# A change to a kernel

A Trainium2 kernel in raw Bass. Each change is traced through the code before it is run; then its result is given, and at the end why.

## The inputs

From the reference program:

~~~python
D_MODEL = 1024
BATCH = 1
SEQ = 256
DEPTH = 2
N_A = DEPTH // 2
N_B = DEPTH - N_A
CONV_W = 3
HEAD_DIM = 64
N_HEADS = D_MODEL // HEAD_DIM
N_KV_HEADS = 4
GROUP = N_HEADS // N_KV_HEADS
WINDOW = 128
BLOCK = 128
ROT_DIM = HEAD_DIM // 4
ROPE_THETA = 500000.0
D_FF = ((8 * D_MODEL // 3 + 255) // 256) * 256
EPS = 1e-6
NEG = -1e30
DEPTH_2 = 1
MLA_HEADS = 8
Q_LORA_RANK = 256
KV_LORA_RANK = 128
QK_NOPE_DIM = 64
QK_ROPE_DIM = 32
V_HEAD_DIM = 64
MLA_SCALE = (QK_NOPE_DIM + QK_ROPE_DIM) ** -0.5
Q_BLOCK = 128
RET_HEADS = 8
RET_HEAD_DIM = 64
RET_CHUNK = 128
D_MIX = MLA_HEADS * V_HEAD_DIM + RET_HEADS * RET_HEAD_DIM
D_FF_2 = 2816
ROPE_THETA_2 = 10000.0
IN_SIZES = (Q_LORA_RANK, KV_LORA_RANK, QK_ROPE_DIM,
            RET_HEADS * RET_HEAD_DIM, RET_HEADS * RET_HEAD_DIM,
            RET_HEADS * RET_HEAD_DIM, RET_HEADS * RET_HEAD_DIM)
D_IN = sum(IN_SIZES)
SPLIT_POINTS = tuple(int(s) for s in np.cumsum(IN_SIZES)[:-1])
_drawn_inputs = setup_inputs
def setup_inputs(seed=0):
    out = dict(first_inputs(seed))
    for name, value in second_inputs(seed + 1).items():
        if name != "x":
            out[name + "_2"] = value
    return out
def setup_inputs(seed=0):
    import zlib
    import numpy as np
    out = dict(_drawn_inputs(seed))
    spreads = {}
    factors = {'b_sinks': 4.022,
     'ffn1_norm_2': 8.0,
     'mix_norm_2': 7.213,
     'q_norm_2': 8.0,
     'kv_norm_2': 8.0,
     'ffn2_norm_2': 23.341}
    for name, (base, spread) in spreads.items():
        noise = np.random.default_rng([zlib.crc32(name.encode()), seed]).standard_normal(out[name].shape)
        drawn = base * np.exp(spread * noise) if base else spread * noise
        out[name] = __import__('jax').numpy.asarray(drawn.astype(out[name].dtype))
    for name, factor in factors.items():
        out[name] = (out[name] * factor).astype(out[name].dtype)
    return out
~~~

## The kernel

This version passes the check below. Parts that the changes do not touch are left out, as marked.

~~~python
import math
from contextlib import ExitStack
import numpy as np
import concourse.bass as bass
from concourse import mybir
F32 = mybir.dt.float32
F32R = mybir.dt.float32r
BF16 = mybir.dt.bfloat16
I32 = mybir.dt.int32
ALU = mybir.AluOpType
ACT = mybir.ActivationFunctionType
AX = mybir.AxisListType
P = 128
D = 1024
# ... lines 15 to 26 left out
CHUNK = 1024
RING = 12
RAW = 4
EARLY = 4
class Phase:
    def __init__(self, mixer, index, first_chunk, first_block):
        self.mixer, self.index = mixer, index
        self.nb, self.cols, self.kd = (8, 384, 1) if mixer else (11, 512, 2)
# ... lines 35 to 57 left out
GAIN_LAT = 64
CONV = 67
FEATS = CONV + 24
C_ID, C_FEATS = 0, 128
C_ROPE = C_FEATS + FEATS
C_MASK = C_ROPE + 32
C_INV = C_MASK + 2 * P
C_REL = C_INV + 32
C_HALF = C_REL + 4 * P
CONSTS = C_HALF + 2
T_SINK, T_DECAY, TAB = 0, 16, 32
def head_at(i, p):
    return (2 * (i // 4) + p) * 4 + i % 4
FILL = {("D", 1): 6, ("T", 1): 7, ("Y10", 2): 8, ("T", 2): 9}
FIRST_BEFORE_TURN = 5
TABLES_AFTER = 24
WARM_UPS = 11
SETS = 6
def heads_of(n):
    a, b = n // 3, n % 3
    return (0, a, 0, 4, 1) if b == 0 else (1, a, 2 * (b - 1), 2, 2)
def exps_until(n, p):
    return 2 * sum(heads_of(i)[3] for i in range(n)) + (p + 1) * heads_of(n)[3]
def columns(n, p):
    t, a, first, count, _ = heads_of(n)
    return slice(8 * a + 4 * p + first, 8 * a + 4 * p + first + count)
def walk_prep(step, t, phase):
    step("turn", t, phase)
    step("parts", t, phase)
def refill(step, freed, n=None):
    for _ in range(len(freed) if n is None else min(n, len(freed))):
        step("R", freed.pop(0), 1, 0)
def walk_block_step(ph, s, shift, step, freed, open_end=None):
    def fill(name):
        if ph.mixer and (name, s) in FILL:
            step("fill", FILL[name, s], 1)
    if not (ph.mixer and s == 0):
# ... lines 95 to 100 stand in the diff
        refill(step, freed, 1)
        step("join", 1, ph.index - 1)
        refill(step, freed, 2)
        return
    if s == 1 and open_end:
        walk_prep(step, 1, ph.index)
    if s == 2:
        step("T", 1, 0, shift)
        fill("Y10")
        if ph.mixer:
            step("Y", 1, 0, shift)
    if s == 0 and not ph.mixer:
        walk_prep(step, 1, ph.index)
    if s >= 1:
        step("D", 0, s - 1, shift)
    fill("D")
    if not (ph.mixer and s == 0):
        step("T", 0, s, shift)
    refill(step, freed)
    fill("T")
    if ph.mixer and s:
        step("Y", 0, s, shift)
    if ph.mixer and s == 1:
        step("parts", 1, ph.index)
    elif s >= 1:
        walk_follower(ph, s - 1, shift, step, freed)
def walk_second_follower(ph, shift, step, freed):
    step("G", 1, 1, shift)
    step("fill", 10, 1)
    step("D", 1, 0, shift)
    step("T", 1, 1, shift)
# ... lines 132 to 146 stand in the diff
    if not first:
        step("D", 1, b - 1, shift)
    if ph.mixer and b == ph.nb - 2:
        step("R", g + early, 1, shift)
        freed += [*range(g + early + 1, g + ph.cg), ph.d_chunk(b - 1)]
    elif ph.mixer:
        step("R", g + early, ph.cg - early, shift)
    if not first:
        step("T", 1, b, shift)
    if not first and not last and not (ph.mixer and b == ph.nb - 2):
        step("R", ph.d_chunk(b - 1), ph.kd, shift)
    if ph.mixer and not first:
        step("Y", 1, b, shift)
def walk_last_follower(ph, step, freed):
    b = ph.nb - 1
    g = ph.g_chunk(b)
    early = 0 if ph.mixer else 2
    step("R", g, early, 0)
    step("G", 1, b, 0)
    step("turn", 0, ph.index + 1)
    step("D", 1, b - 1, 0)
    step("parts", 0, ph.index + 1)
    freed += [*range(g + early, g + ph.cg), *range(ph.d_chunk(b - 1), ph.d_chunk(b - 1) + ph.kd)]
    step("T", 1, b, 0)
    if ph.mixer:
        step("Y", 1, b, 0)
    refill(step, freed, 2 if ph.mixer else 3)
def last_product(ph, step, freed):
    step("D", 1, ph.nb - 1, 0)
    step("tail", 1, ph.index)
    freed += range(ph.d_chunk(ph.nb - 1), ph.d_chunk(ph.nb - 1) + ph.kd)
def walk_phase(eng, ph, step, trips, freed, open_end=None):
    per = RING // (ph.cg + ph.kd)
    start = 3 if trips else ph.nb
    for s in range(start):
        walk_block_step(ph, s, 0, step, freed, open_end)
    if trips:
        with eng.Fori(0, trips) as turn:
            for s in range(start, start + per):
                walk_block_step(ph, s, turn, step, freed)
        for s in range(start + per * trips, ph.nb):
            walk_block_step(ph, s, 0, step, freed)
    last = ph.nb - 1
    if ph is FFN4:
        walk_follower(ph, last, 0, step, freed)
        step("D", 0, last, 0)
        step("D", 1, last, 0)
        step("finish",)
        return
    step("D", 0, last, 0)
    step("tail", 0, ph.index)
    step("join", 0, ph.index)
    walk_last_follower(ph, step, freed)
def walk_attention(step, freed, open_end):
    def project(j, t, c):
        step("proj", j, t, c)
        if t == 1:
            freed.append(B_FIRST + 4 * j + c)
    def projects(j, t, cs=range(4)):
        for c in cs:
            project(j, t, c)
    def output(t, kt):
        step("O", t, kt)
        if t == 1:
            freed.append(B_WO + kt)
    project(0, 0, 0)
    open_end()
    step("second", 0)
    projects(0, 0, range(1, 4))
    step("join", 1, FFN1.index)
    project(1, 0, 0)
# ... lines 218 to 226 stand in the diff
    step("exp_table",)
    projects(1, 1, range(3))
    step("QKT", 0, 0)
    project(1, 1, 3)
    step("S", 0)
    refill(step, freed, 1)
    step("E", 0)
    step("rope", 1, 0)
    project(2, 0, 0)
    project(2, 0, 1)
    step("QKT", 1, 0)
    project(2, 0, 2)
    project(2, 0, 3)
    step("rope", 0, 1)
    step("N", 0)
# ... lines 242 to 253 stand in the diff
    step("S", 2)
    step("E", 2)
# ... lines 256 to 269 stand in the diff
    output(0, 0)
    output(0, 1)
    step("N", 3)
    step("QKT", 1, 1)
    output(0, 2)
    refill(step, freed, 1)
    step("PT", 3, 0)
    step("PT", 3, 1)
    step("S", 4)
    step("PV", 3)
    step("AT", 0, 1)
    step("E", 4)
    for kt in range(3, 6):
        output(0, kt)
    step("N", 4)
    refill(step, freed, 2)
    step("PT", 4, 0)
    step("PT", 4, 1)
    step("S", 5)
    step("E", 5)
    step("PV", 4)
    for kt in range(6, 8):
        output(0, kt)
    output(1, 0)
    step("N", 5)
    refill(step, freed, 2)
    step("PT", 5, 0)
    step("PT", 5, 1)
    step("tail", 0, B_INDEX)
    output(1, 1)
    step("PV", 5)
    step("AT", 1, 1)
    output(1, 2)
    output(1, 3)
    step("join", 0, B_INDEX)
    output(1, 4)
    refill(step, freed, 1)
    walk_prep(step, 0, B_INDEX + 1)
    for kt in range(5, 7):
        output(1, kt)
    refill(step, freed, 4)
def walk_latent(step, freed, open_end):
# ... lines 312 to 315 left out
    def projects(i, t, cs=range(4)):
        for c in cs:
            project(i, t, c)
            if t == 1 and len(freed) > 1:
                refill(step, freed, 1)
# ... lines 321 to 327 left out
    refill(step, freed, 1)
    projects(0, 0, range(1, 4))
    walk_prep(step, 1, C_INDEX)
    refill(step, freed)
# ... lines 332 to 334 left out
    refill(step, freed)
# ... lines 336 to 353 left out
    refill(step, freed, 1)
# ... lines 355 to 357 left out
    for v in range(1, 8):
        step("MN", v - 1)
        step("MS", v)
        refill(step, freed, v % 2)
# ... lines 362 to 382 left out
    refill(step, freed, 1)
# ... lines 384 to 389 left out
    refill(step, freed, 1)
# ... lines 391 to 396 left out
    refill(step, freed, 1)
# ... lines 398 to 402 left out
    refill(step, freed, 1)
# ... lines 404 to 412 left out
    step("GNout", 0)
    refill(step, freed, 1)
    output(1, 0)
    step("GNout", 1)
    refill(step, freed, 1)
    output(1, 1)
    step("GT", 0)
    step("RY", 0)
    output(1, 2)
    step("RL", 0)
    step("GT", 1)
    step("RY", 1)
    output(1, 3)
    step("RL", 1)
    refill(step, freed, 4)
    for kt in range(4, 8):
        output(0, kt)
    step("tail", 0, C_INDEX)
    step("join", 0, C_INDEX)
    for kt in range(4, 6):
        output(1, kt)
    refill(step, freed, 1)
    walk_prep(step, 0, C_INDEX + 1)
    for kt in range(6, 8):
        output(1, kt)
    step("tail", 1, C_INDEX)
    step("join", 1, C_INDEX)
    refill(step, freed, 2)
def walk(eng, step):
    freed = []
    step("start",)
    step("turn", 0, 0)
    step("first", 0, 0, FIRST_BEFORE_TURN)
    step("parts", 0, 0)
    step("turn", 1, 0)
    step("first", 0, FIRST_BEFORE_TURN, KT)
    step("fill", 0, 1)
# ... lines 450 to 458 stand in the diff
    def end_of(ph):
        last_product(ph, lambda *a: step(*a, ph=ph), freed)
    def end_of_attention():
        step("O", 1, KT - 1)
        freed.append(B_WO + KT - 1)
        step("tail", 1, B_INDEX)
    walk_phase(eng, FFN1, lambda *a: step(*a, ph=FFN1), 4, freed, lambda: end_of(MIX))
    walk_attention(lambda *a: step(*a, ph=None), freed, lambda: end_of(FFN1))
    walk_phase(eng, FFN2, lambda *a: step(*a, ph=FFN2), 4, freed, end_of_attention)
    walk_phase(eng, FFN3, lambda *a: step(*a, ph=FFN3), 4, freed, lambda: end_of(FFN2))
    walk_latent(lambda *a: step(*a, ph=None), freed, lambda: end_of(FFN3))
    walk_phase(eng, FFN4, lambda *a: step(*a, ph=FFN4), 3, freed)
def two_pi_parts():
    parts, rest = [], 2 * math.pi
    for _ in range(5):
        unit = 2.0 ** (math.floor(math.log2(rest)) - 6)
        parts.append(math.floor(rest / unit) * unit)
        rest -= parts[-1]
    return parts
def build(nc, x_in, stream, consts_in, table_in, pos_in, posts_in, out):
    with ExitStack() as ctx:
        def sem(name):
            return ctx.enter_context(nc.semaphore(name))
        def rows2(name):
            return [sem(f"{name}{t}") for t in range(2)]
        at = [(nc.sbuf_base + 63) // 64 * 64]
        def place(name, shape, dt, offset=None):
            size = int(np.prod(shape[1:])) * (2 if dt == BF16 else 4)
            if offset is None:
                offset = at[0]
                at[0] += (size + 63) // 64 * 64
            assert offset + size <= nc.sbuf_usable_end, (name, offset + size)
            return nc.alloc_sbuf_tensor_at(name, shape, dt, offset=offset)
        raw = place("raw", [P, RAW * CHUNK], F32)
        w_high_at = at[0]
        w_high = place("w_high", [P, RING * CHUNK], F32R)
        w_low = place("w_low", [P, RING * CHUNK], F32R)
# ... lines 496 to 519 left out
        hg = [place(f"hg{t}", [P, D], F32) for t in range(2)]
# ... lines 521 to 526 left out
        early = place("early", [P, EARLY * CHUNK], F32)
# ... lines 528 to 559 left out
        mpT_at = at[0]
        mpT = [place(f"mpT{i}", [P, 4 * P], F32) for i in range(2)]
        sd = [place(f"sd{i}", [P, 2, 2, SEQ], F32, p_at + i * 4096) for i in range(2)]
        yo = [place(f"yo{t}", [P, 512], F32, p_at + 2048 * t) for t in range(2)]
        ttmp = [place(f"ttmp{i}", [P, 8, RHALF], F32, (p_at + 2048, p_at + 3072, mpT_at + 2048, mpT_at + 3072)[i]) for i in range(4)]
        dm_at = [mq_at + 1536 * i for i in range(4)] + [mkT_at + 1536 * i for i in range(4)]
        dm = [place(f"dm{i}", [P, 3 * P], F32, dm_at[i]) for i in range(8)]
        dtmp = [place(f"dtmp{i}", [P, P], F32) for i in range(2)]
        ident = consts[:, C_ID:C_ID + P]
        feats = consts[:, C_FEATS:C_ROPE]
        rope1 = consts[:, C_ROPE:C_ROPE + 32].rearrange("p (t c f) -> p t c f", t=2, c=2)
        mask = consts[:, C_MASK:C_MASK + SEQ]
        inv_freq = consts[:, C_INV:C_INV + 32]
        rel = consts[:, C_REL:C_HALF]
        half_mean = consts[:, C_HALF:CONSTS]
        ss = [stat[:, 50 + 2 * t:52 + 2 * t] for t in range(2)]
        ms = [stat[:, 2 + t:3 + t] for t in range(2)]
        rr = [stat[:, 4 + t:5 + t] for t in range(2)]
        pss = [stat[:, 54 + 2 * t:56 + 2 * t] for t in range(2)]
        ss_end = stat[:, 58:59]
        pms = [stat[:, 8 + t:9 + t] for t in range(2)]
        prr = [stat[:, 10 + t:11 + t] for t in range(2)]
        lss = [stat[:, 12 + 2 * t:14 + 2 * t] for t in range(2)]
        lms = [stat[:, 16 + 2 * t:18 + 2 * t] for t in range(2)]
        lrr = [stat[:, 20 + 2 * t:22 + 2 * t] for t in range(2)]
        half_neg = stat[:, 24:32]
        one_neg = stat[:, 32:48]
        pos_f = stat[:, 48:50]
        ang, kang, tang, cang, cosT, sinT = (trig[:, i, :] for i in range(6))
        cos2 = cosT.rearrange("p (t f) -> p t f", t=2)
        sin2 = sinT.rearrange("p (t f) -> p t f", t=2)
        lg_r2, lg_ax, lg_e, lg_s, lg_z, lg_p, lg = (decay_t[:, i, :] for i in range(7))
        pD = [ctx.enter_context(nc.psum_tensor(f"pD{t}", [P, D], F32)) for t in range(2)]
        pG = [ctx.enter_context(nc.psum_tensor(f"pG{t}", [P, 512], F32)) for t in range(2)]
        pT = [ctx.enter_context(nc.psum_tensor(f"pT{t}", [P, 512], F32)) for t in range(2)]
        w_loaded = [sem(f"w_loaded{i}") for i in range(RAW)]
        early_loaded = [sem(f"early_loaded{i}") for i in range(EARLY)]
        w_high_done = sem("w_high_done")
# ... lines 598 to 604 stand in the diff
        out_by_pool, out_by_act, out_by_dve, out_stored = sem("out_by_pool"), sem("out_by_act"), sem("out_by_dve"), sem("out_stored")
        d_quarter, end_m, end_r, end_w = sem("d_quarter"), sem("end_m"), sem("end_r"), sem("end_w")
        h_ready, ss_ready, r_ready = (rows2(n) for n in ("h_ready", "ss_ready", "r_ready"))
        pss_ready, pr_ready = (rows2(n) for n in ("pss_ready", "pr_ready"))
        hT_psum, hg_ready, xh_ready, xT_ready = (rows2(n) for n in ("hT_psum", "hg_ready", "xh_ready", "xT_ready"))
        g_done0, d_done0 = sem("g_done0"), sem("d_done0")
        d_half = rows2("d_half")
        gate_ready, act_ready, actT_psum = (rows2(n) for n in ("gate_ready", "act_ready", "actT_psum"))
        cuT_ready, conv_done, ah_ready, aT_ready = (rows2(n) for n in ("cuT_ready", "conv_done", "ah_ready", "aT_ready"))
        halo_zero = sem("halo_zero")
        q_done0 = sem("q_done0")
        qkv_ready, rope_done, qkT_psum = rows2("qkv_ready"), sem("rope_done"), rows2("qkT_psum")
        kqT_act, kqT_dve = rows2("kqT_act"), rows2("kqT_dve")
        s_done, sm_ready, p_ready, pn_ready = sem("s_done"), sem("sm_ready"), sem("p_ready"), sem("pn_ready")
        sink_set = sem("sink_set")
        pT_psum, pT_ready, pv_done = sem("pT_psum"), sem("pT_ready"), sem("pv_done")
        aoh_ready, aoT_ready = (rows2(n) for n in ("aoh_ready", "aoT_ready"))
        x_done0, u_done0 = sem("x_done0"), sem("u_done0")
        x_out, lat_ss, lr_ready = rows2("x_out"), sem("lat_ss"), sem("lr_ready")
        latT_psum, latf_ready, lath_ready, latT_ready = (sem(n) for n in ("latT_psum", "latf_ready", "lath_ready", "latT_ready"))
        u_out, mqk_ready, mT_psum = rows2("u_out"), rows2("mqk_ready"), sem("mT_psum")
        mqT_ready, mkT_ready = rows2("mqT_ready"), rows2("mkT_ready")
        ms_psum, mmax_ready, mp_ready = sem("ms_psum"), sem("mmax_ready"), sem("mp_ready")
        mpT_psum, mpT_ready, mpv_done = sem("mpT_psum"), sem("mpT_ready"), sem("mpv_done")
        mn_ready, vm_ready, vc_ready = sem("mn_ready"), sem("vm_ready"), sem("vc_ready")
        rrope_done = rows2("rrope_done")
        rT_psum, rqT_ready, rkT_ready = sem("rT_psum"), sem("rqT_ready"), sem("rkT_ready")
        dm_exp, dm_ready = sem("dm_exp"), sem("dm_ready")
        rs_psum, sd_ready, rpv_done = sem("rs_psum"), sem("sd_ready"), sem("rpv_done")
        rgate, silu_ready = sem("rgate"), sem("silu_ready")
        gn_var, gn_r, gs_ready = sem("gn_var"), sem("gn_r"), sem("gs_ready")
        sq_ready, var_psum, ros_ready, yo_ready = sem("sq_ready"), sem("var_psum"), sem("ros_ready"), sem("yo_ready")
        catT_psum, cath_ready, catT_ready = (rows2(n) for n in ("catT_psum", "cath_ready", "catT_ready"))
        trig_ready, sincos_ready = sem("trig_ready"), sem("sincos_ready")
        pool_chain, ve_chain = sem("pool_chain"), sem("ve_chain")
        ax_ready, e_ready, lg_ready = sem("ax_ready"), sem("e_ready"), sem("lg_ready")
        def slot(c):
            return c % RING * CHUNK
        def raw_of(c):
            if RAW <= c < RAW + EARLY:
                return early[:, (c - RAW) * CHUNK:(c - RAW + 1) * CHUNK]
# ... lines 646 to 662 left out
        def pv_bank(t, a):
            return pG[t][:] if a else pD[t][:, 0:512]
# ... lines 665 to 680 left out
        def _(sp):
# ... lines 682 to 705 left out
            for ready, t, half in ((out_by_pool, 0, 0), (out_by_act, 0, 1), (out_by_dve, 1, 1)):
                sp.wait_ge(ready, 1)
                sp.dma_start(out_half(t, half), hg[t][:, 512 * half:512 * half + 512]).then_inc(out_stored, 16)
            sp.wait_ge(out_stored, 64)
        @block.gpsimd
        def _(pool):
# ... lines 712 to 780 left out
            def rope(t, part, ph):
# ... lines 782 to 787 left out
                co, si = (rope1[:, t, i, :].unsqueeze(1).broadcast_to([P, n, ROT_HALF]) for i in range(2))
# ... lines 789 to 796 left out
            def S(n, ph):
                for p in range(2):
# ... lines 799 to 803 left out
                    pool.tensor_copy(unit(sm, n, p, 1)[:, :, P * keys:P * keys + 1],
                                     table[:, T_SINK:T_SINK + 16][:, columns(n, p)].unsqueeze(2)).then_inc(sink_set, 1)
# ... lines 806 to 810 left out
            def VC(t, ph):
                pool.wait_ge(vm_ready, t + 1)
                z = rv[t][:].rearrange("p (a f) -> p a f", f=HD)
                pool.tensor_tensor(z, z, gn[t][:, 0, :].unsqueeze(2).broadcast_to([P, RET_HEADS, HD]), ALU.subtract).then_inc(vc_ready, 1)
# ... lines 815 to 821 left out
            def finish(ph):
# ... lines 823 to 825 left out
                pool.tensor_scalar(hg[0][:, 0:512], hg[0][:, 0:512], rr[0], None, ALU.mult).then_inc(out_by_pool, 1)
# ... lines 827 to 829 left out
            in_loop = ("G", "D", "T", "Y", "R")
            def step(name, *args, ph=None):
                if name in steps:
                    steps[name](*args, ph)
            walk(NoLoop(), lambda name, *a, ph=None: None if name in in_loop else step(name, *a, ph=ph))
        @block.scalar
        def _(sc):
# ... lines 837 to 845 left out
            def refill(first, n, shift, ph):
                for c in range(first + RING, first + RING + n):
                    if c < N_CHUNKS:
                        split_high(c + shift * RING, c, shift)
# ... lines 850 to 854 left out
            def fill(first, n, ph):
# ... lines 856 to 865 left out
            def high_parts(t, high, n):
                for half in range(2):
                    sc.wait_ge(hg_ready[t], n + half + 1)
                    sc.activation(high[t][:, 4 * half:4 * half + 4, :].rearrange("p k r -> p (k r)"),
                                  hg[t][:, 512 * half:512 * half + 512], ACT.Copy).then_inc(xh_ready[t], 1)
# ... lines 871 to 878 left out
            def second(t, ph):
                high_parts(t, x2h, xT_base(B_INDEX) + 2)
            def scaled(t, cols):
                return sc.activation(hg[t][:, cols], hg[t][:, cols], ACT.Copy, scale=rr[t])
            def finish(ph):
# ... lines 884 to 896 left out
                sc.dma_start(out_half(1, 0), hg[1][:, left]).then_inc(out_stored, 16)
# ... lines 898 to 904 left out
            def G(t, b, shift, ph):
# ... lines 906 to 908 left out
                elif ph.mixer and b == 0:
                    sc.wait_ge(first_done1, 1)
# ... lines 911 to 914 left out
                sc.activation(gate[t][:], pG[t][:, 0:256], ACT.Copy if ph.mixer else ACT.Silu,
                              scale=rr[t]).then_inc(gate_ready[t], 1)
            def T(t, b, shift, ph):
                n = ph.first_block + b + 1 + shift * (RING // (ph.cg + ph.kd))
                sc.wait_ge(actT_psum[t], n)
                if ph.mixer:
# ... lines 921 to 929 left out
                    sc.activation(yT[t][:], cv[b % 3][:, P * t:P * t + P], ACT.Copy,
                                  scale=feats[:, CONV + 3 * b:CONV + 3 * b + 1]).then_inc(cuT_ready[t], 1)
# ... lines 932 to 940 left out
            def proj(j, t, c, ph):
                if c == 3:
# ... lines 943 to 945 left out
                    src = pG[t][:] if j == 2 else pD[t][:, 512 * j:512 * j + 512]
# ... lines 947 to 992 left out
            def U(t, ph):
# ... lines 994 to 999 left out
                for half in range(2):
                    sc.activation(mq[:, 4 * half:4 * half + 4, :], (pG, pT)[half][0][:, 0:384].rearrange("p (a f) -> p a f", a=4),
                                  ACT.Copy, scale=lrr[t][:, 0:1]).then_inc(u_out[t], 1)
                sc.activation(mk[:, :, 0:NOPE], pG[1][:].rearrange("p (a f) -> p a f", a=8), ACT.Copy,
                              scale=lrr[t][:, 1:2]).then_inc(u_out[t], 1)
                sc.activation(mv[t][:], pT[1][:], ACT.Copy, scale=lrr[t][:, 1:2]).then_inc(u_out[t], 1)
            def MT(t, ph):
                sc.wait_ge(mT_psum, 2 * t + 1)
                for half in range(2):
                    sc.activation(mqT[:, 4 * half:4 * half + 4, P * t:P * (t + 1)],
                                  (pG, pT)[half][0][0:QK, :].rearrange("p (a r) -> p a r", a=4), ACT.Copy).then_inc(mqT_ready[t], 1)
            def ME(v, ph):
# ... lines 1012 to 1017 left out
                for x in range(2):
                    hd = 2 * j + x
                    sc.activation(mp[v % 2][:, x, :], pG[v % 2][:, SEQ * x:SEQ * (x + 1)], ACT.Exp, bias=negm[t][:, hd:hd + 1],
# ... lines 1021 to 1026 left out
            def RT(t, ph):
                sc.wait_ge(rT_psum, 2 * t + 1)
                sc.activation(rqT[:, :, P * t:P * (t + 1)], pG[0][:].rearrange("p (a r) -> p a r", a=4),
# ... lines 1030 to 1053 left out
                sc.activation(xTh[t][:, 0:4, :].rearrange("p k r -> p (k r)"), pD[t][:, 512:1024], ACT.Copy).then_inc(cath_ready[t], 1)
            def SQ(part, ph):
                if part == 0:
                    sc.wait_ge(mpv_done, 8)
                sc.wait_ge(rpv_done, 2 * part + 2)
                sc.activation(sq[part][:], pT[part][:], ACT.Square).then_inc(sq_ready, 1)
                sc.activation(roS[:, 2 * part:2 * part + 2, :].rearrange("p i r -> p (i r)"), pT[part][:], ACT.Copy).then_inc(ros_ready, 1)
            def RY(t, ph):
                sc.wait_ge(yo_ready, t + 1)
                sc.activation(xTh[t][:, 4:8, :].rearrange("p k r -> p (k r)"), yo[t][:], ACT.Copy).then_inc(cath_ready[t], 1)
            steps = dict(start=start, exp_table=exp_table, fill=fill, R=refill, turn=turn, parts=parts, second=second, finish=finish,
                         tail=tail, G=G, T=T, Y=Y, proj=proj, QKT=QKT, E=E, PT=PT, AT=AT, X=X, LAT=LAT, U=U, MT=MT, ME=ME, MPT=MPT, RT=RT, decay=decay, gate=gate_r, silu=silu, MAT=MAT, SQ=SQ, RY=RY)
            walk(sc, lambda name, *a, ph=None: steps[name](*a, ph) if name in steps else None)
        @block.vector
        def _(ve):
            links = [0]
            def chain(ins):
                links[0] += 1
                return ins.then_inc(ve_chain, 1)
            def joined():
                ve.wait_ge(ve_chain, links[0])
            def split_low(c, static):
                ve.wait_ge(w_high_done, c + 1)
                ve.tensor_tensor(w_low[:, slot(static):slot(static) + CHUNK], raw_of(static),
                                 w_high[:, slot(static):slot(static) + CHUNK].bitcast(F32), ALU.subtract).then_inc(w_split, 1)
            def refill(first, n, shift, ph):
                for c in range(first + RING, first + RING + n):
                    if c < N_CHUNKS:
                        split_low(c + shift * RING, c)
            def start(ph):
                ve.memset(warm[:], 0.0).then_inc(warm_ready, 1)
                ve.wait_ge(ident_loaded, 16)
            def sinks():
                ve.wait_ge(tables_loaded, 48)
                chain(ve.tensor_scalar(nsink[:], table[:, T_SINK:T_SINK + 16], -1.0, None, ALU.mult))
            def fill(first, n, ph):
                for c in range(first, first + n):
                    split_low(c, c)
# ... lines 1092 to 1097 stand in the diff
                                     ALU.mult).then_inc(hg_ready[t], 1)
            def low_parts(t, high, low, n):
                for half in range(2):
                    ve.wait_ge(xh_ready[t], n + half + 1)
                    ve.tensor_tensor(low[t][:, 4 * half:4 * half + 4, :].rearrange("p k r -> p (k r)"),
                                     hg[t][:, 512 * half:512 * half + 512],
                                     high[t][:, 4 * half:4 * half + 4, :].rearrange("p k r -> p (k r)").bitcast(F32),
                                     ALU.subtract).then_inc(xT_ready[t], 1)
            def turn(t, p, ph):
                if p == 1 and t == 0:
                    sinks()
                gained(t, GAIN[p], 2 * p)
            def parts(t, p, ph):
                low_parts(t, xTh, xTl, xT_base(p))
            def second(t, ph):
                ve.wait_ge(xT_ready[t], xT_base(B_INDEX) + 2)
                gained(t, GAIN["q"], 2 * B_INDEX)
                low_parts(t, x2h, x2l, xT_base(B_INDEX) + 2)
            def finish(ph):
                k = FFN4.index
                left, right, fourth = slice(0, 512), slice(512, 1024), slice(768, 1024)
                def added(t, cols, branch):
                    return ve.scalar_tensor_tensor(h[t][:, cols], branch, 0.5, h[t][:, cols],
                                                   ALU.mult, ALU.add).then_inc(h_ready[t], 1)
                def weighted(t, cols):
                    return ve.tensor_tensor(hg[t][:, cols], h[t][:, cols], post[:, cols], ALU.mult)
                ve.wait_ge(post_loaded, 16 * (POST_NORMS + 1))
                for half, cols in enumerate((left, right)):
                    branch_done(ve, 0, k, half)
                    added(0, cols, pD[0][:, cols])
                    ve.wait_ge(h_ready[0], 2 * k + half + 1)
                    chain(weighted(0, cols))
                joined()
                ve.wait_ge(ss_ready[0], 2 * (LAST + 1))
                ve.tensor_scalar(ms[0], ss[0][:, 0:1], ss[0][:, 1:2], EPS, ALU.add, ALU.add).then_inc(end_m, 1)
                branch_done(ve, 1, k, 0)
                added(1, left, pD[1][:, left])
                ve.wait_ge(d_quarter, 1)
# ... lines 1136 to 1148 left out
                ve.scalar_tensor_tensor(hg[1][:, right], h[1][:, right], rr[1], post[:, right],
                                        ALU.mult, ALU.mult).then_inc(out_by_dve, 1)
            def tail(t, k, ph):
                if k < POST_NORMS:
                    ve.wait_ge(post_loaded, 16 * (k + 1))
                    for half in range(2):
                        cols = slice(512 * half, 512 * half + 512)
                        ve.wait_ge(pss_ready[t], 2 * k + half + 1)
                        chain(ve.tensor_tensor(hg[t][:, cols], pD[t][:, cols], post[:, cols], ALU.mult))
            def join(t, k, ph):
# ... lines 1159 to 1161 left out
                for half in range(2):
# ... lines 1163 to 1165 left out
                    branch, factor = (hg, prr[t]) if k < POST_NORMS else (pD, 1.0 if k == C_INDEX else 0.5)
                    ve.scalar_tensor_tensor(h[t][:, cols], branch[t][:, cols], factor, h[t][:, cols],
                                            ALU.mult, ALU.add).then_inc(h_ready[t], 1)
            def G(t, b, shift, ph):
                n = ph.first_block + b + 1 + shift * (RING // (ph.cg + ph.kd))
                ve.wait_ge(gate_ready[t], n)
                if ph.mixer:
                    ve.scalar_tensor_tensor(act[t][:, 0:P], pG[t][:, 256:384], rr[t], gate[t][:, P:2 * P],
                                            ALU.mult, ALU.mult).then_inc(act_ready[t], 1)
                else:
                    ve.scalar_tensor_tensor(act[t][:], pG[t][:, 256:512], rr[t], gate[t][:],
                                            ALU.mult, ALU.mult).then_inc(act_ready[t], 1)
            def T(t, b, shift, ph):
                n = ph.first_block + b + 1 + shift * (RING // (ph.cg + ph.kd))
                if ph.mixer:
                    ve.wait_ge(cuT_ready[t], 2 * (b + 1))
                    taps = [feats[:, CONV + 3 * b + w:CONV + 3 * b + w + 1] for w in range(3)]
# ... lines 1183 to 1197 left out
            def rope(t, part, ph):
# ... lines 1199 to 1203 left out
                co, si = (rope1[:, t, i, :].unsqueeze(1).broadcast_to([P, 12, ROT_HALF]) for i in range(2))
# ... lines 1205 to 1209 left out
            def QKT(t, part, ph):
                ve.wait_ge(qkT_psum[t], 2 + part)
                src = pG[t][:] if part else pD[t][:, 512:1024]
# ... lines 1213 to 1226 left out
            def N(n, ph):
                t, _, _, count, keys = heads_of(n)
                for p in range(2):
# ... lines 1230 to 1233 left out
                    ve.tensor_tensor(unit(pr, n, p, 0), unit(pr, n, p, 0),
                                     lrec[t][:, cols].unsqueeze(2).broadcast_to([P, count, P * keys]), ALU.mult).then_inc(pn_ready, 1)
# ... lines 1236 to 1240 left out
            def LAT(t, ph):
                ve.wait_ge(latT_psum, t + 1)
                g = feats[:, GAIN_LAT:GAIN_LAT + 3].unsqueeze(2).broadcast_to([P, 3, P])
# ... lines 1244 to 1246 left out
            def RROPE(t, part, ph):
# ... lines 1248 to 1251 left out
                co, si = (x[:, t, :].unsqueeze(1).broadcast_to([P, 8, RHALF]) for x in (cos2, sin2))
# ... lines 1253 to 1264 left out
            def U(t, ph):
# ... lines 1266 to 1274 left out
                ve.tensor_copy(mk[:, :, NOPE:QK], kp.unsqueeze(1).broadcast_to([P, MLA_HEADS, PE_DIM])).then_inc(mqk_ready[t], 1)
                wide = [x.unsqueeze(1).broadcast_to([P, 8, half]) for x in (co, si)]
                rotate(mq[:, :, NOPE:NOPE + half], mq[:, :, NOPE + half:QK], *wide, tmp).then_inc(mqk_ready[t], 1)
            def MT(t, ph):
                ve.wait_ge(mT_psum, 2 * t + 2)
                for half in range(2):
                    ve.tensor_copy(mkT[:, 4 * half:4 * half + 4, P * t:P * (t + 1)],
                                   (pG, pT)[half][1][0:QK, :].rearrange("p (a r) -> p a r", a=4)).then_inc(mkT_ready[t], 1)
            def MS(v, ph):
                t, j = v // 4, v % 4
                ve.wait_ge(ms_psum, v + 1)
                chain(ve.tensor_reduce(mx[t][:, 2 * j:2 * j + 2], pG[v % 2][:].rearrange("p (x k) -> p x k", x=2), AX.X, ALU.max,
# ... lines 1287 to 1289 left out
            def MN(v, ph):
# ... lines 1291 to 1294 left out
                ve.tensor_tensor(mp[v % 2][:], mp[v % 2][:], lrec[t][:, 2 * j:2 * j + 2].unsqueeze(2).broadcast_to([P, 2, SEQ]),
# ... lines 1296 to 1301 left out
            def RT(t, ph):
                ve.wait_ge(rT_psum, 2 * t + 2)
                ve.tensor_copy(rkT[:, :, P * t:P * (t + 1)], pG[1][:].rearrange("p (a r) -> p a r", a=4)).then_inc(rkT_ready, 1)
            def RM(i, ph):
# ... lines 1306 to 1313 left out
                for jt in range(2):
                    for x in range(2):
                        ve.scalar_tensor_tensor(sd[i % 2][:, x, jt, :], pG[x][:, SEQ * jt:SEQ * (jt + 1)], HD ** -0.5,
                                                dm[2 * i + x][:, P * (1 - jt):P * (3 - jt)], ALU.mult, ALU.mult).then_inc(sd_ready, 1)
            def GNvar(part, ph):
                ve.wait_ge(var_psum, part + 1)
                ve.tensor_scalar(gn[part][:, 2, :], pT[0][:, 8 * part:8 * part + 8], EPS, None, ALU.add).then_inc(gn_var, 1)
            def GNout(part, ph):
                gated = rqk_both[:, :, 512 + 256 * part:768 + 256 * part].rearrange("p t (a f) -> p t a f", f=HD)
                r = gn[part][:, 3, :].rearrange("p (t a) -> p t a", t=2).unsqueeze(3).broadcast_to([P, 2, 4, HD])
                ve.wait_ge(silu_ready, 1)
                ve.wait_ge(gn_r, part + 1)
                ve.tensor_tensor(gated, gated, r, ALU.mult).then_inc(gs_ready, 1)
            def RY(t, ph):
                ve.wait_ge(catT_psum[t], 1)
                ve.wait_ge(ros_ready, 2)
                ve.tensor_tensor(yo[t][:].rearrange("p (i r) -> p i r", i=4), roS[:, :, P * t:P * (t + 1)],
                                 pG[t][:].rearrange("p (i r) -> p i r", i=4), ALU.mult).then_inc(yo_ready, 1)
            def MAT(t, ph):
                ve.wait_ge(cath_ready[t], 1)
                ve.tensor_tensor(xTl[t][:, 0:4, :].rearrange("p k r -> p (k r)"), pD[t][:, 512:1024],
                                 xTh[t][:, 0:4, :].rearrange("p k r -> p (k r)").bitcast(F32), ALU.subtract).then_inc(catT_ready[t], 1)
            def RL(t, ph):
                ve.wait_ge(cath_ready[t], 2)
                ve.tensor_tensor(xTl[t][:, 4:8, :].rearrange("p k r -> p (k r)"), yo[t][:],
                                 xTh[t][:, 4:8, :].rearrange("p k r -> p (k r)").bitcast(F32), ALU.subtract).then_inc(catT_ready[t], 1)
            steps = dict(start=start, fill=fill, R=refill, turn=turn, parts=parts, second=second, finish=finish, tail=tail, join=join, G=G, T=T, Y=Y,
                         rope=rope, QKT=QKT, S=S, N=N, AT=AT, LAT=LAT, U=U, RROPE=RROPE, MT=MT, MS=MS, MN=MN, VC=VC, RT=RT, RM=RM, GNvar=GNvar, GNout=GNout,
                         MAT=MAT, RY=RY, RL=RL)
            walk(ve, lambda name, *a, ph=None: steps[name](*a, ph) if name in steps else None)
        @block.tensor
        def _(pe):
            def three_passes(dst, ah, al, where, n, start, stop):
                hi, lo = w_high[:, where:where + n], w_low[:, where:where + n]
                pe.matmul(dst, ah, hi, start=start, stop=False)
                pe.matmul(dst, ah, lo, start=False, stop=False)
                return pe.matmul(dst, al, hi, start=False, stop=stop)
            def turned(dst, src):
                return pe.transpose(dst, src, ident)
            def start(ph):
                pe.wait_ge(warm_ready, 1)
                for _ in range(WARM_UPS):
                    pe.matmul(pD[1][:, 0:512], warm[:, 0:P], warm[:], start=True, stop=True)
# ... lines 1357 to 1363 stand in the diff
                            pe.wait_ge(first_loaded[i], 16)
                    mm = pe.matmul(pG[t][:, 0:MIX.cols], hg[t][:, kt * P:(kt + 1) * P],
                                   first_w[:, kt * MIX.cols:(kt + 1) * MIX.cols], start=kt == 0, stop=kt == KT - 1)
                if kt1 == KT:
                    mm.then_inc(first_done1 if t else g_done0, 1)
            def turn(t, p, ph):
                for kt in range(KT):
                    if kt % 4 == 0:
                        if p == 0:
                            pe.wait_ge(x1_loaded if t else x0_loaded, 16)
                        else:
                            pe.wait_ge(h_ready[t], 2 * (p - 1) + kt // 4 + 1)
                    mm = turned((pG, pT)[kt // 4][t][:, kt % 4 * P:(kt % 4 + 1) * P], h[t][:, kt * P:(kt + 1) * P])
                    if kt % 4 == 3:
                        mm.then_inc(hT_psum[t], 1)
            def G(t, b, shift, ph):
                if ph.mixer and b == 0:
                    return
                c0 = ph.g_chunk(b)
                have = 0
                for kt in range(KT):
                    if b == 0 and kt % 4 == 0:
                        pe.wait_ge(xT_ready[t], xT_base(ph.index) + kt // 4 + 1)
                    need = ((kt + 1) * ph.cols - 1) // CHUNK + 1
                    if need > have and t == 0:
                        pe.wait_ge(w_split, c0 + need + shift * RING)
                    mm = three_passes(pG[t][:, 0:ph.cols], xTh[t][:, kt, :], xTl[t][:, kt, :], slot(c0 + kt * ph.cols // CHUNK) + kt * ph.cols % CHUNK, ph.cols,
                                      kt == 0, kt == KT - 1)
                    have = need
                    if t == 1 and (kt + 1) * ph.cols // CHUNK > kt * ph.cols // CHUNK:
                        mm.then_inc(w_freed, 1)
                    if t == 0 and kt == KT - 1:
                        mm.then_inc(g_done0, 1)
            def T(t, b, shift, ph):
                n = ph.first_block + b + 1 + shift * (RING // (ph.cg + ph.kd))
                pe.wait_ge(act_ready[t], n)
                if ph.mixer:
                    turned(pT[t][:, 0:P], gate[t][:, 0:P])
# ... lines 1402 to 1432 left out
            def proj(j, t, c, ph):
                dst = pG[t][:] if j == 2 else pD[t][:, 512 * j:512 * j + 512]
# ... lines 1435 to 1449 left out
            def QKT(t, part, ph):
# ... lines 1451 to 1455 left out
                for i in range(4):
                    first = 512 + 512 * part + P * i
                    mm = turned((pG[t][:] if part else pD[t][:, 512:1024])[:, i * P:(i + 1) * P], qkv[t][:, first:first + P])
# ... lines 1459 to 1537 left out
            def U(t, ph):
# ... lines 1539 to 1544 left out
                for k in range(3):
# ... lines 1546 to 1548 left out
                    for half in range(2):
                        if k < 2:
                            mm = three_passes((pG, pT)[half][0][:, 0:384], latTh[:, k, :], latTl[:, k, :], slot(w) + 384 * half, 384,
                                              k == 0, k == 1)
                        else:
                            mm = three_passes((pG, pT)[half][1][:], latTh[:, k, :], latTl[:, k, :], slot(w) + 512 * half, 512, True, True)
# ... lines 1555 to 1558 left out
            def MT(t, ph):
                pe.wait_ge(mqk_ready[t], 2)
                for i, src in enumerate((mq, mk)):
                    for hd in range(MLA_HEADS):
                        mm = turned((pG, pT)[hd // 4][i][0:QK, hd % 4 * P:(hd % 4 + 1) * P], src[:, hd, :])
                    mm.then_inc(mT_psum, 1)
            def MS(v, ph):
# ... lines 1566 to 1572 left out
                for x in range(2):
                    hd = 2 * j + x
                    mm = pe.matmul(pG[v % 2][:, SEQ * x:SEQ * (x + 1)], mqT[:, hd, P * t:P * (t + 1)], mkT[:, hd, :],
# ... lines 1576 to 1594 left out
            def RT(t, ph):
# ... lines 1596 to 1601 left out
                for i in range(2):
                    for k in range(4):
                        mm = turned(pG[i][:, P * k:P * (k + 1)], rqk[t][:, 512 * i + P * k:512 * i + P * (k + 1)])
                    mm.then_inc(rT_psum, 1)
            def RS(i, ph):
# ... lines 1607 to 1611 left out
                for jt in range(2):
                    for x in range(2):
                        part = slice(HD * x, HD * (x + 1))
                        mm = pe.matmul(pG[x][:, SEQ * jt:SEQ * (jt + 1)], rkT[part, i, P * jt:P * (jt + 1)], rqT[part, i, :],
# ... lines 1616 to 1640 left out
            def GT(t, ph):
                pe.wait_ge(gs_ready, 2)
                pe.wait_ge(sd_ready, 16)
                for k in range(4):
                    mm = turned(pG[t][:, P * k:P * (k + 1)], rqk[t][:, 512 + P * k:512 + P * (k + 1)])
# ... lines 1646 to 1654 left out
            steps = dict(start=start, turn=turn, first=first, G=G, D=Dn, T=T, proj=proj, QKT=QKT, S=S, PT=PT, PV=PV, O=O, X=X, LAT=LAT_,
# ... lines 1656 to 1681 left out
        both = w["ffn_w_gate_up"][layer]
# ... lines 1683 to 1706 left out
def shape_constants(feats):
    f32 = np.float32
    c = np.zeros((P, CONSTS), f32)
    c[:, C_FEATS:C_ROPE] = feats
# ... lines 1711 to 1725 left out
def kernel(**inputs):
# ... lines 1727 to 1731 left out
    feats = np.ascontiguousarray(np.concatenate(
# ... lines 1733 to 1736 left out
    arrays = {
        "x": np.ascontiguousarray(w["x"][0]),
        "stream": weight_chunks(w),
        "consts": shape_constants(feats),
        "table": np.ascontiguousarray(np.broadcast_to(row, (P, TAB))),
# ... lines 1742 to 1751 left out
~~~

## The check

Each version is built for the chip and then run in the instruction-level simulator with its race detector on. The run must end, and the outputs must be finite and agree with the reference within bounds. A version can fail by a data race, a semaphore race, a deadlock, NaN or inf, wrong values, a read of memory that it has not written, or a refusal by the build. The simulator fills memory that was never written with NaN and refuses most reads of bytes that still belong to an earlier tile.

## Change 1, to the kernel above

~~~diff
--- before.py
+++ after.py
@@ -95,6 +95,8 @@
         step("G", 0, s, shift)
     if ph.mixer and s == 1:
         step("G", 1, 0, shift)
+    if ph.mixer and s == 3:
+        refill(step, freed, 1)
     if s == 0 and open_end:
         open_end()
         step("T", 0, 0, shift)
@@ -132,15 +134,19 @@
     step("fill", 11, 1)
     step("Y", 1, 1, shift)
     freed += [ph.g_chunk(1) + i for i in range(ph.cg)] + [ph.d_chunk(0)]
-    refill(step, freed, 2)
+    refill(step, freed, 1)
 def walk_follower(ph, b, shift, step, freed):
     if ph.mixer and b == 1:
         walk_second_follower(ph, shift, step, freed)
         return
     g, first, last = ph.g_chunk(b), b == 0, b == ph.nb - 1
     early = (0 if ph.mixer else 2) if first else 1 if ph.mixer else 3
-    step("R", g, early, shift)
-    step("G", 1, b, shift)
+    if ph.mixer:
+        step("G", 1, b, shift)
+        step("R", g, early, shift)
+    else:
+        step("R", g, early, shift)
+        step("G", 1, b, shift)
     if not ph.mixer:
         step("R", g + early, ph.cg - early, shift)
         early = ph.cg
@@ -218,9 +224,9 @@
     walk_prep(step, 1, B_INDEX)
     refill(step, freed)
     projects(1, 0, range(1, 4))
+    step("second", 1)
     step("rope", 0, 0)
     projects(0, 1, range(3))
-    step("second", 1)
     refill(step, freed, 2)
     project(0, 1, 3)
     refill(step, freed, 2)
@@ -242,12 +248,12 @@
     step("PT", 0, 0)
     step("PT", 0, 1)
     step("S", 1)
-    refill(step, freed, 1)
     step("E", 1)
     step("PV", 0)
     project(2, 1, 0)
     project(2, 1, 1)
     step("N", 1)
+    refill(step, freed, 1)
     step("AT", 0, 0)
     step("PT", 1, 0)
     step("PT", 1, 1)
@@ -256,14 +262,14 @@
     step("PV", 1)
     project(2, 1, 2)
     step("N", 2)
-    refill(step, freed, 1)
     step("QKT", 0, 1)
     project(2, 1, 3)
+    refill(step, freed, 1)
     step("rope", 1, 1)
-    refill(step, freed, 1)
     step("PT", 2, 0)
     step("PT", 2, 1)
     step("S", 3)
+    refill(step, freed, 1)
     step("PV", 2)
     step("AT", 1, 0)
     step("E", 3)
@@ -450,9 +456,9 @@
     step("G", 0, 0, 0, ph=MIX)
     step("first", 1, 0, KT // 2)
     step("fill", 1, 1)
+    step("fill", 2, 1)
     step("T", 0, 0, 0, ph=MIX)
     step("first", 1, KT // 2, KT)
-    step("fill", 2, 1)
     step("Y", 0, 0, 0, ph=MIX)
     step("fill", 3, 3)
     walk_phase(eng, MIX, lambda *a: step(*a, ph=MIX), 0, freed)
@@ -598,7 +604,7 @@
         w_split = sem("w_split")
         w_freed = sem("w_freed")
         first_loaded = [sem(f"first_loaded{i}") for i in range(FIRST)]
-        first_done1, warm_ready = sem("first_done1"), sem("warm_ready")
+        first_done1, warm_ready, first_quarter = sem("first_done1"), sem("warm_ready"), sem("first_quarter")
         x0_loaded, x1_loaded = sem("x0_loaded"), sem("x1_loaded")
         ident_loaded, tables_loaded = sem("ident_loaded"), sem("tables_loaded")
         post_loaded = sem("post_loaded")
@@ -1092,6 +1098,13 @@
             def gained(t, col, n):
                 for half in range(2):
                     ve.wait_ge(hT_psum[t], n + half + 1)
+                    if t == 0 and col == 0 and half == 0:
+                        for q in range(2):
+                            g = feats[:, 2 * q:2 * q + 2].unsqueeze(2).broadcast_to([P, 2, P])
+                            ve.tensor_tensor(hg[0][:, 256 * q:256 * q + 256].rearrange("p (k r) -> p k r", k=2),
+                                             pG[0][:, 256 * q:256 * q + 256].rearrange("p (k r) -> p k r", k=2), g,
+                                             ALU.mult).then_inc(hg_ready[0] if q else first_quarter, 1)
+                        continue
                     g = feats[:, col + 4 * half:col + 4 * half + 4].unsqueeze(2).broadcast_to([P, 4, P])
                     ve.tensor_tensor(hg[t][:, 512 * half:512 * half + 512].rearrange("p (k r) -> p k r", k=4),
                                      (pG, pT)[half][t][:].rearrange("p (k r) -> p k r", k=4), g,
@@ -1357,7 +1370,9 @@
                 pe.wait_ge(ident_loaded, 16)
             def first(t, kt0, kt1, ph):
                 for kt in range(kt0, kt1):
-                    if kt % 4 == 0:
+                    if t == 0 and kt == 0:
+                        pe.wait_ge(first_quarter, 1)
+                    if kt % 4 == (2 if t == 0 and kt < 4 else 0):
                         pe.wait_ge(hg_ready[t], kt // 4 + 1)
                     if t == 0:
                         for i in range((kt * MIX.cols + CHUNK - 1) // CHUNK, ((kt + 1) * MIX.cols - 1) // CHUNK + 1):
~~~

### Trace

1. The diff, hunk by hunk.
   - `walk_block_step`: one `refill` after G(0,3) in the mixer phase; touches `freed`, ring slots, `w_freed`, `w_high_done`, `w_split`.
   - `walk_second_follower`: the closing refill drops from 2 to 1.
   - `walk_follower`: in the mixer, `R` moves behind `G(1, b)`.
   - Attention: `second(1)` moves before `rope(0, 0)`; touches `hg[1]`, `x2h`, `x2l`, and reads of `pG[1]` and `pT[1]`.
   - Attention: three refills move later.
   - `walk`: `fill(2, 1)` moves before `T(0, 0)`.
   - A new semaphore, `first_quarter`.
   - `gained`: for t=0, col 0, half 0, one multiply becomes two of 256 columns; touches `pG[0]`, `hg[0]`, `first_quarter`, `hg_ready[0]`.
   - PE `first`: kt=0 waits on `first_quarter`, and the `hg_ready[0]` wait moves to kt=2; writes `pG[0]`.

2. Mixer refills. `384 * 8 / 1024` gives 3 G chunks and 1 D chunk per block. The second follower appends `g_chunk(1) + 0..2` and `d_chunk(0)`, four entries. Formerly 2 were refilled there and 2 at the unconditional `refill` of s=3. Now it is 1, then 1 after G(0,3), then 2. `freed.pop(0)` keeps the order, so DVE's `wait_ge(w_high_done, c + 1)` still sees increasing chunks. The twelve fills (0, 1, 2, 3-5, 6, 7, 8, 9, 10, 11) cover the first ring, so PE's early blocks do not need the later refills. `G(1,1)` and `D(1,0)` precede these refills in PE order. This closes.

3. `R` behind `G(1, b)`. Could ACT block PE? PE has no `R` step, and for t=1 its G has no `w_split` wait. ACT G(1,b) waits for PE's product, and the refill then needs slots freed by that same product. For b=6 the later `R`, g+1, still follows, so chunk order holds. No cycle appears in the printed lines.

4. `second(1)` moved earlier. DVE waits `xT_ready[1]` for both halves of `parts`, so `hg[1]` has been read before it is rewritten. `pG[1]` and `pT[1]` hold the turn from `walk_prep(step, 1, B_INDEX)`. The intervening projections for t=0 write `pD[0]`, and `projects(0, 1, range(3))` writes `pD[1]`. ACT waits `hg_ready[1]`, which no longer sits behind the rope on DVE. The rope's scratch placement is left out; nothing printed conflicts.

5. Attention refills. Before the first of them, `freed` holds three entries. Old lengths: 3, 2, 4, 5, 4, 5, 4. New: 3, 5, 4, 5, 6, 5, 4. The list never runs empty and ends at the same length, after refills of projection chunks 5, 6 and 7, which load output chunks 5 to 7 if `B_WO` follows the twelve projection chunks. `output(0, 0)` comes later. Closed.

6. `fill(2, 1)` before `T(0, 0)`. The middle of ACT's `fill` is left out. In PE order, the second half of `first(1, ...)` follows PE T(0,0), whose `act_ready[0]` comes from the G step before the fill. Even if the fill waited for `first_done1`, no cycle would arise from these lines.

7. Counts in `gained`. The q=0 operation increments `first_quarter`, the q=1 operation `hg_ready[0]`. With `half == 0` that is still one `hg_ready[0]` increment, and `continue` leaves half 1 unchanged. The shapes agree: 256 columns viewed as 2 by 128 against a `[P, 2, P]` broadcast. `GAIN[0]` is in left-out lines. The branch is evidently for the first turn, where PE waits; were its column not 0, PE would stall on `first_quarter`.

8. Does ACT read `hg[0][:, 0:512]` safely when it waits only on the q=1 increment? The first DVE instruction precedes the second on a queue that the Trainium skill, on its PSUM page, calls strict FIFO for VectorE. With ACT's wait on the q=1 increment, that order covers the q=0 write too. The point stays minor beside the next step.

9. PE `first`, by hand. `turn(0, 0)` transposes `h[0]` into `(pG, pT)[kt // 4][t]`: kt 0..3 fill `pG[0]` columns 0..511, kt 4..7 fill `pT[0]`. DVE's `gained` reads `pG[0][:, 0:256]` at q=0 and `pG[0][:, 256:512]` at q=1. The product writes `pe.matmul(pG[t][:, 0:MIX.cols], ...)`, which for t=0 is `pG[0][:, 0:384]`, with `start=kt == 0`. So the product's destination is the very bank that holds the turned input.
   - Before: kt=0 waited `hg_ready[0] >= 1`, the increment of the single 512-column read. All of `pG[0]` had been read before the first matmul wrote it.
   - After: kt=0 waits `first_quarter >= 1`, which says only that columns 0..255 have been read. The `hg_ready[0]` wait comes at kt=2, after two matmuls into `pG[0][:, 0:384]`.

10. Could another wait order them? Between them PE has only `first_loaded[i]` waits, set by DMA with no tie to DVE. PE and DVE run independent streams. Right after its first increment DVE begins the q=1 read of columns 256..511, while PE issues kt=0 into columns 0..383. Columns 256..383 overlap directly: the product can overwrite transposed values before DVE reads them. Even the disjoint columns lie in one bank and the same quadrants, and the Trainium skill's PSUM page says a TensorE write against a VectorE read there raises `PSUM_COLLISION`. No increment orders the q=1 read before the kt=0 or kt=1 writes.

11. Weighing. The refill moves, `second(1)` and the fill close on the printed lines. The quarter split removes the only order between DVE's read of `pG[0][:, 256:512]` and PE's first product into the same bank. It lies at the start of the kernel, so it is met before anything else. Corrupted values could follow, but the unordered access is what a race detector meets first. A hang remains possible only if the unseen `GAIN[0]` is not 0. The forecast is a data race on `pG[0]`.

Verdict before the run: it fails with a data race (chance of passing: 4 in 100).

### Result

The version failed with a data race.

~~~text
PsumBankConflict: PSUM bank conflict (core 0): PE WRITE(pG0) and the earlier DVE READ(pG0) both use PSUM bank 4, partitions 0-31, and nothing orders them: the earlier instruction is DVE instruction #3 and engine PE is only synchronized with DVE instructions through #2.
Prior Instruction I-2206 : DVE TensorTensor out=[dt.float32@hg0_84_set+256:[[1024, 128], [1, 256]]] in=[dt.float32@pG0_set+256:[[512, 128], [1, 256]], dt.float32@consts_61_set+130:[[1053, 128], [1, 2], [0, 128]]] op=AluOpType.mult  update:S[hg_ready0]++1
Current Instruction I-3762 :  PE Matmult wait:S[first_loaded0]>=16 out=[dt.float32@pG0_set:[[512, 128], [1, 384]]] in=[dt.float32@first_w_95_set:[[3072, 128], [1, 384]], dt.float32@hg0_84_set:[[1024, 128], [1, 128]]] start_tensor_calc=True stop_tensor_calc=False tile_size=(128, 128) tile_position=(0, 0) 
~~~

## Trying a fix

Step 9 found it: DVE #3 is the q=1 read of `pG0_set+256`; I-3762 is the kt=0 product, while PE is ordered only through #2, `first_quarter`. The turned half needs another bank: `pG[1]` is idle until `turn(1, 0)`, and the early wait can stay.

~~~diff
--- before.py
+++ after.py
@@ -1103,5 +1103,5 @@
                             g = feats[:, 2 * q:2 * q + 2].unsqueeze(2).broadcast_to([P, 2, P])
                             ve.tensor_tensor(hg[0][:, 256 * q:256 * q + 256].rearrange("p (k r) -> p k r", k=2),
-                                             pG[0][:, 256 * q:256 * q + 256].rearrange("p (k r) -> p k r", k=2), g,
+                                             pG[1][:, 256 * q:256 * q + 256].rearrange("p (k r) -> p k r", k=2), g,
                                              ALU.mult).then_inc(hg_ready[0] if q else first_quarter, 1)
                         continue
@@ -1389,5 +1389,6 @@
                         else:
                             pe.wait_ge(h_ready[t], 2 * (p - 1) + kt // 4 + 1)
-                    mm = turned((pG, pT)[kt // 4][t][:, kt % 4 * P:(kt % 4 + 1) * P], h[t][:, kt * P:(kt + 1) * P])
+                    bank = pG[1] if t == 0 and p == 0 and kt < 4 else (pG, pT)[kt // 4][t]
+                    mm = turned(bank[:, kt % 4 * P:(kt % 4 + 1) * P], h[t][:, kt * P:(kt + 1) * P])
                     if kt % 4 == 3:
                         mm.then_inc(hT_psum[t], 1)
~~~

PE writes `pG[0]` while DVE finishes reading `pG[1]`. Before `turn(1, 0)` rewrites `pG[1]`, `first(0, 0, 5)` has waited for `hg_ready[0] >= 2` at kt=4, so both quarter reads are done. Counts and PSUM size stay. The message's `consts_61_set+130` confirms column 0. The remaining risk is a fault hidden in the moved refills, the earlier `second(1)` or the earlier fill, whose middles are left out. Chance of passing: 80 in 100.

The patched version passed the check.

The run confirms that the turned half may sit in `pG[1]` while PE writes `pG[0]`; the patched version was not run on a chip. The patch cures the fault: the two engines now use different banks. It keeps the whole change and adds no wait, but `pG[1]` is no longer free until DVE's q=1 read of it is done, which PE learns from its `hg_ready[0]` wait at kt=2. That nothing in left-out lines used it there was a guess, which the pass bears out. No hunk was tested alone.

## Why change 1 failed

The deciding rule is in the message and in the Trainium skill's PSUM page: accesses by two engines to one bank and quadrant must be ordered. Before the change, one 512-column multiply read the whole bank, and PE's wait on its `hg_ready[0]` increment also guarded the reuse of `pG[0]` as the product's destination.

A chip would be harmed whenever the two overlap in time (not run): the same page gives `PSUM_COLLISION` with wrong read data, and PE could also overwrite columns 256 to 383 before DVE reads them.

The trace in hindsight. Step 9 decided it, with step 10 showing that no other wait orders the pair. Recounted: 256 to 383 is the overlap, `freed` in step 5 runs 3, 5, 4, 5, 6, 5, 4, and the fills that step 2 lists are ten steps that cover the twelve chunks 0 to 11.

Step 7's open doubt is settled: the two-part branch ran in the first turn, so `GAIN[0]` is 0. Step 3's wait in ACT `G`, step 4's rope scratch and step 6's `fill` rested on left-out lines. Those reorderings stay in the patched version, so the check accepts them there.

To carry over. When one wait is split so that a matmul may start after part of its input is ready, check whether its output lands in the PSUM bank still being read to make the rest, because the old wait also guarded that bank's reuse.
